# A change to a kernel

A Trainium2 kernel in raw Bass. Each change is traced through the code before it is run; then its result is given, and at the end why.

## The inputs

From the reference program:

~~~python
D_MODEL = 1024
BATCH = 1
SEQ = 256
DEPTH = 2
CTX_LEN = 256
GRID_W = 64
HEAD_DIM = 64
A_Q_HEADS = 6
A_KV_HEADS = 2
F_GROUPS = 4
F_GROUP_CH = 64
C_Q_HEADS = 6
C_KV_HEADS = 2
WINDOW = 128
Q_BLOCK = 128
ROPE_THETA = 10000.0
AXIS_ROT = HEAD_DIM // 2
D_FF = -(-8 * D_MODEL // (3 * 256)) * 256
NORM_EPS = 1e-6
NEG_INF = -1e30
Q_A_W = A_Q_HEADS * HEAD_DIM
KV_A_W = A_KV_HEADS * HEAD_DIM
F_W = F_GROUPS * F_GROUP_CH
Q_C_W = C_Q_HEADS * HEAD_DIM
KV_C_W = C_KV_HEADS * HEAD_DIM
IN_WIDTH = Q_A_W + 2 * KV_A_W + F_W + Q_C_W + 2 * KV_C_W
MIX_WIDTH = Q_A_W + F_W + Q_C_W
NEG_INF_2 = -1e30
FORCE_SCORE = 1e6
DA_HEADS = 4
DA_HEAD_DIM = 64
DA_V_DIM = 2 * DA_HEAD_DIM
SSM_HEADS = 8
SSM_HEAD_DIM = 64
SSM_D_INNER = SSM_HEADS * SSM_HEAD_DIM
SSM_GROUPS = 2
SSM_STATE = 128
SSM_CONV = 4
SSM_CHUNK = 256
SSM_CONV_CH = SSM_D_INNER + 2 * SSM_GROUPS * SSM_STATE
NSA_HEADS = 8
NSA_KV_GROUPS = 2
NSA_HEAD_DIM = 64
NSA_CMP_BLOCK = 32
NSA_CMP_STRIDE = 16
NSA_SEL_BLOCK = 64
def setup_inputs(seed=0):
    out = dict(first_inputs(seed))
    for name, value in second_inputs(seed + 1).items():
        if name != "x":
            out[name + "_2"] = value
    return out
def setup_inputs(seed=0):
    import zlib
    import numpy as np
    out = dict(_drawn_inputs(seed))
    spreads = {}
    factors = {'g_mix': 2.932,
     'q_norm': 2.96,
     'k_norm': 3.81,
     'sink': 64.0,
     'nsa_q_gain_2': 4.528,
     'nsa_k_gain_2': 5.41,
     'mla_cq_gain_2': 3.252,
     'mla_qn_gain_2': 3.255,
     'mla_qr_gain_2': 3.277,
     'mla_kn_gain_2': 3.705,
     'mla_kr_gain_2': 4.889}
    for name, (base, spread) in spreads.items():
        noise = np.random.default_rng([zlib.crc32(name.encode()), seed]).standard_normal(out[name].shape)
        drawn = base * np.exp(spread * noise) if base else spread * noise
        out[name] = jnp.asarray(drawn.astype(out[name].dtype))
    for name, factor in factors.items():
        out[name] = (out[name] * factor).astype(out[name].dtype)
    return out
~~~

## The kernel

This version passes the check below. Parts that the changes do not touch are left out, as marked.

~~~python
import math
import numpy as np
import concourse.bass as bass
from concourse import mybir
F32 = mybir.dt.float32
F32R = mybir.dt.float32r
U32 = mybir.dt.uint32
ALU = mybir.AluOpType
ACT = mybir.ActivationFunctionType
AX_X = mybir.AxisListType.X
P = 128
T = 256
NT = T // P
D = 1024
KT = D // P
HD = 64
F = 2816
FC = F // P
# ... lines 19 to 21 left out
RING = 4
# ... lines 23 to 31 left out
    at, where = 0, {}
# ... lines 33 to 51 left out
        self.sem, self.base = nc.alloc_semaphore(name), 0
    def __call__(self, n):
        return self.sem, self.base + n
    def passed(self, n):
        self.base += n
class Chain:
    def __init__(self, eng, steps):
        self.eng, self.steps = eng, steps
# ... lines 60 to 66 left out
class Program:
    def __init__(self, nc, ap):
        self.nc, self.ap = nc, ap
        def sb(name, *shape):
            return nc.alloc_sbuf_tensor(name, [P, *shape], F32)
        self.ring = sb("ring", RING, SLOT)
        self.x = sb("x_res", NT, D)
        self.ctx = sb("ctx_res", NT, D)
# ... lines 75 to 80 left out
        self.big = sb("big", 24 * T)
        self.srcH = nc.alloc_sbuf_tensor("src_hi", [P, KT, T], F32R)
        self.srcL = nc.alloc_sbuf_tensor("src_lo", [P, KT, T], F32R)
        self.actH = nc.alloc_sbuf_tensor("act_hi", [P, T], F32R)
# ... lines 85 to 87 left out
        self.wH = nc.alloc_sbuf_tensor("w_hi", [P, 3, PIECE], F32R)
        self.wL = nc.alloc_sbuf_tensor("w_lo", [P, 3, PIECE], F32R)
        self.work = sb("work", 3072)
# ... lines 91 to 94 left out
        self.xn = self.big[:, 4096:6144].rearrange("p (t d) -> p t d", t=NT)
# ... lines 96 to 107 left out
        self.trip = nc.alloc_sbuf_tensor("trip", [P, 2], mybir.dt.int32)
        self.idx = nc.alloc_sbuf_tensor("idx", [P, 8], U32)
        self.psum = nc.alloc_psum_tensor("bank", [P, 8, 512], F32)
        self.ps = [self.psum[:, i, :] for i in range(8)]
        self.slot_loaded = [Signal(nc, f"slot_loaded{i}") for i in range(RING)]
        self.dn_loaded = [Signal(nc, f"dn_loaded{i}") for i in range(RING)]
        self.slot_free = Signal(nc, "slot_free")
        self.w_hi = [Signal(nc, f"w_hi{i}") for i in range(3)]
        self.w_lo = [Signal(nc, f"w_lo{i}") for i in range(3)]
        self.w_used = [Signal(nc, f"w_used{i}") for i in range(3)]
# ... lines 118 to 122 left out
    def sig(self, name):
        if name not in self.names:
            self.names[name] = Signal(self.nc, name)
        return self.names[name]
# ... lines 127 to 134 left out
    def col(self, name, i=0, n=KT):
        a = COLS[name][0]
        return self.cols[:, a + i * n:a + i * n + n]
    def load_chunk(self, sp, stream, c, g, turn=0, wait=True):
# ... lines 139 to 154 left out
        g0, c = self.used, self.preloaded
# ... lines 156 to 183 left out
    def wait_chunk(self, pe, g, turn=0):
# ... lines 185 to 189 left out
        def _(act):
            for dst, src in jobs:
                act.dma_start(dst, src).then_inc(done.sem, 16)
            act.wait_ge(*done(16 * len(jobs)))
        @block.vector
        def _(dve):
            chain = Chain(dve, p.sig("dve_chain"))
            chain(dve.memset(p.neg_half[:], -0.5))
# ... lines 198 to 213 left out
    part = p.big[:, 0:6 * D]
# ... lines 215 to 220 left out
    g0 = p.used
# ... lines 222 to 227 left out
        def _(sp):
            p.load_stream(sp)
# ... lines 230 to 328 left out
def norm_rows(p, chain, eng, src, gains, junk, on_pool=False):
    parts, tiles, heads, n = src.shape
    first = 224 if on_pool else 0
# ... lines 332 to 335 left out
    if on_pool:
        half = n // 2
# ... lines 338 to 348 left out
    for a, k, gain in gains:
# ... lines 350 to 385 left out
class Turned:
    def __init__(self, groups, mix=None):
        self.groups, self.mix = groups, mix
        ks = [k0 + i for sources, k0 in groups for i in range(len(sources) // NT)]
# ... lines 390 to 397 left out
def normed_dve(p, dve, f, split):
    normed, squared, turned, kept_v, kept_a, hi, lo, final = front_signals(p)
# ... lines 400 to 429 left out
def normed_act(p, act, f, split, loads=()):
    normed, squared, turned, kept_v, kept_a, hi, lo, final = front_signals(p)
# ... lines 432 to 457 left out
def normed_pe(p, pe, f):
    normed, squared, turned, kept_v, kept_a, hi, lo, final = front_signals(p)
# ... lines 460 to 480 left out
    for j, (sources, _) in enumerate(f.groups):
# ... lines 482 to 496 left out
def turned_act(p, act, f, split, loads=()):
# ... lines 498 to 510 left out
def turned_dve(p, dve, f, split):
    hi, lo = p.sig("src_hi_ready"), p.sig("src_ready")
# ... lines 513 to 531 left out
def front_passed(p, f):
    normed, squared, turned, kept_v, kept_a, hi, lo, final = front_signals(p)
# ... lines 534 to 547 left out
def src_alone(p, f, loads=()):
# ... lines 549 to 551 left out
        def _(pool):
            rsqrts(p, pool, [NT] * f.stats)
        @block.vector
        def _(dve):
            normed_dve(p, dve, f, lambda q: None)
        @block.scalar
        def _(act):
            normed_act(p, act, f, lambda q: None, loads)
            end_loads(p, act, loads)
        @block.tensor
        def _(pe):
            normed_pe(p, pe, f)
# ... lines 564 to 569 left out
        def _(pe):
            for j, (sources, _) in enumerate(groups):
                if j >= 4:
                    pe.wait_ge(*(kept_a if j % 2 else kept_v)((j - 4) // 2 + 1))
                for i, s in enumerate(sources):
                    parts, w = s.shape
                    mm = pe.transpose(p.ps[j % 4][0:w, i * P:i * P + parts], s, p.ident[0:parts, 0:parts])
                mm.then_inc(turned.sem, 1)
        @block.vector
        def _(dve):
            for j in range(0, n, 2):
                sources, dst = groups[j]
                dve.wait_ge(*turned(j + 1))
                dve.tensor_copy(dst, p.ps[j % 4][0:sources[0].shape[1], 0:dst.shape[1]]).then_inc(kept_v.sem, 1)
        @block.scalar
        def _(act):
            for j in range(1, n, 2):
                sources, dst = groups[j]
                act.wait_ge(*turned(j + 1))
                act.activation(dst, p.ps[j % 4][0:sources[0].shape[1], 0:dst.shape[1]],
                               ACT.Copy).then_inc(kept_a.sem, 1)
# ... lines 591 to 612 left out
def linear(p, front, n_tok, n_feat=0, out=None, out_feat=None, residual=None, gate=None, side=None,
# ... lines 614 to 616 left out
    n, g0 = n_tok + n_feat, p.used
# ... lines 618 to 623 left out
    with nc.Block(no_gpsimd_drain=True) as block:
        @block.sync
        def _(sp):
            p.load_stream(sp)
        @block.gpsimd
        def _(pool):
            if is_norm:
                rsqrts(p, pool, [NT] * front.stats)
            if beside is not None:
                beside(pool, taken)
# ... lines 634 to 652 left out
        def _(pe):
            (normed_pe if is_norm else turned_pe)(p, pe, front)
            def product(c, k, m, start, stop):
                b = (2 * c + k // 4) % 3
                wh, wl = [v[:, b, :].rearrange("p (k n) -> p k n", k=4)[:, k % 4, :] for v in (p.wH, p.wL)]
# ... lines 658 to 744 left out
def ffn(p, front, residual, gate=None, loads=()):
    nc = p.nc
    n, g0 = FC, p.used
    GATE, UP, DOWN = 0, 1, 2
    exp_ready, half_ready, act_hi, act_ready = (p.sig("ffn_exp_ready"), p.sig("ffn_half_ready"),
# ... lines 750 to 752 left out
    a_ready, step_done = p.sig("ffn_a_ready"), p.sig("ffn_dve_step")
# ... lines 754 to 765 left out
    def at(signal, turn, k):
        return signal.sem, turn * RING + (signal.base + k)
    def piece(c, kind):
        return p.ring[:, (g0 + c) % RING, kind * PIECE:(kind + 1) * PIECE]
    with nc.Block(no_gpsimd_drain=True) as block:
        @block.sync
        def _(sp):
            p.load_stream(sp)
        @block.gpsimd
        def _(pool):
            rsqrts(p, pool, [NT])
        @block.scalar
        def _(act):
# ... lines 779 to 782 left out
            def step(c, turn):
# ... lines 784 to 805 left out
        def _(pe):
            def step(c, turn):
# ... lines 808 to 832 left out
        def _(dve):
            def lo(c, turn, kind):
                dve.wait_ge(*at(p.w_hi[kind], turn, c + 1))
                dve.tensor_tensor(p.wL[:, kind, :], piece(c, kind), p.wH[:, kind, :].bitcast(F32),
                                  ALU.subtract).then_inc(p.w_lo[kind].sem, 1)
            def step(c, turn):
# ... lines 839 to 888 left out
    S = p.work[:, 0:1024].rearrange("p (b n) -> p b n", b=2)
# ... lines 890 to 986 left out
def heads_to_T(src, first, count, dst, d=HD):
# ... lines 988 to 1009 left out
        def _(pool):
            rsqrts(p, pool, [16 if queries else 4])
        @block.vector
        def _(dve):
            norm_rows(p, Chain(dve, p.sig("dve_chain")), dve, src,
                      gains if queries else [(0, 2, gains[1][2])], p.work[:])
def cut_rows(rows, a, n):
    return [rows[:, t, a + i * P:a + i * P + P] for i in range(n) for t in range(NT)]
def block1_attention(p, proj, l, x_tokens):
# ... lines 1019 to 1030 left out
    early = 2 if x_tokens else 1
# ... lines 1032 to 1047 left out
        return sum(sink_of(i) is not None for i in range(u))
# ... lines 1049 to 1052 left out
    with p.nc.Block(no_gpsimd_drain=True) as block:
        @block.gpsimd
        def _(pool):
            for b in range(nb):
                src, t = token_rows(b)
                for g, a in enumerate((512, 1408)):
                    pool.tensor_copy(v1[:, b, 2 * g:2 * g + 2, 0:HD],
                                     src[:, t, a:a + 2 * HD].rearrange("p (k d) -> p k d", k=2)
                                     ).then_inc(v_kept.sem, 1)
            pool.memset(v1[:, 0:nb, :, HD:HD + 1], 1.0).then_inc(v_kept.sem, 1)
        @block.tensor
        def _(pe):
            def turn_job(j):
                u, kind, i = jobs[j]
# ... lines 1067 to 1074 left out
                else:
                    at = 384 if i == 0 else 1280
# ... lines 1077 to 1125 left out
        def _(act):
            def keep_turned(j):
                u, kind, i = jobs[j]
                act.wait_ge(*turned(j + 1))
                dst = qT[:, i, :] if kind == "q" else kT[:, i, 0:n]
                act.activation(dst, p.ps[6 + u % 2][:, 0:dst.shape[1]], ACT.Copy).then_inc(turn_kept.sem, 1)
            def keep_probs(u):
                if u >= 2:
                    act.wait_ge(*pv(u - 1))
                for h in range(2):
                    act.wait_ge(*pt_ready(2 * u + h + 1))
                    act.activation(PT[u % 2][:, h, 0:n], p.ps[4 + h][:, 0:n], ACT.Copy).then_inc(pt_kept.sem, 1)
# ... lines 1138 to 1156 left out
        def _(dve):
            chain = Chain(dve, p.sig("dve_chain"))
            chain(dve.tensor_scalar(p.neg_sink[:, :], p.row(ROWS1, "sink"), -1.0, None, ALU.mult))
            def maxima(u):
# ... lines 1161 to 1171 left out
                else:
# ... lines 1173 to 1175 left out
                    dve.tensor_tensor(st[:, 4:6], st[:, 2:4], ns, ALU.subtract).then_inc(negmax.sem, 1)
            def keep(u):
# ... lines 1178 to 1186 left out
                dve.tensor_tensor(proj[:, t, q_at(m):q_at(m) + P].rearrange("p (h d) -> p h d", h=2), o[:, :, 0:HD],
                                  st[:, 6:8].unsqueeze(2).broadcast_to([P, 2, HD]), ALU.mult).then_inc(done.sem, 1)
# ... lines 1189 to 1199 left out
def block1(p, first_loads, last_loads):
    x, ctx = p.x, p.ctx
    px = p.proj[:, :, 0:A_COLS]
    pc = p.projc[:]
    for l in range(2):
        adaln(p, l, first_loads if l == 0 else ())
        linear(p, Normed(x, p.scl[:, 0, 0, :], p.mod[:, 0:8, 0]), 6, out=px,
               loads=[gate_load(p, 0, 0), gate_load(p, 1, 0)])
# ... lines 1208 to 1214 left out
        linear(p, block1_mix(px), 4, residual=x, gate=p.gates[:, 0, :])
        ffn(p, Normed(x, p.scl[:, 1, 0, :], p.mod[:, 16:24, 0], banks=(0, 1, 2, 3)), x, p.gates[:, 1, :],
            loads=[gate_load(p, 0, 1)] if l == 0 else last_loads)
# ... lines 1218 to 1229 left out
        def _(act):
            for v, s in jobs:
                act.activation(s, v, ACT.Exp, scale=-1.0).then_inc(e.sem, 1)
        @block.vector
        def _(dve):
            chain = Chain(dve, p.sig("dve_chain"))
            for i, (v, s) in enumerate(jobs):
                dve.wait_ge(*e(i + 1))
                silu_rest(chain, dve, v, s)
# ... lines 1239 to 1255 left out
        def _(dve):
            chain = Chain(dve, p.sig("dve_chain"))
            lr = p.row(ROWS2, "da_lam").rearrange("p (a b d) -> p a b d", a=2, b=2)
            prod = p.work[:, 0:128].rearrange("p (a d) -> p a d", a=2)
            chain(dve.tensor_tensor(prod, lr[:, :, 0, :], lr[:, :, 1, :], ALU.mult))
            dve.tensor_reduce(p.small[:, 36:38], prod, AX_X, ALU.add).then_inc(dots_ready.sem, 1)
            dve.wait_ge(*dots_ready(1))
            dve.wait_ge(*exp_ready(1))
            chain(dve.tensor_tensor(lam, p.small[:, 38:39], p.small[:, 39:40], ALU.subtract))
            chain(dve.tensor_scalar(lam, lam, LAM_INIT, None, ALU.add))
        @block.scalar
        def _(act):
            act.wait_ge(*dots_ready(1))
            act.activation(p.small[:, 38:40], p.small[:, 36:38], ACT.Exp).then_inc(exp_ready.sem, 1)
# ... lines 1270 to 1288 left out
        def _(pool):
            rsqrts(p, pool, [4 * NT])
        @block.vector
        def _(dve):
            chain = Chain(dve, p.sig("dve_chain"))
            w = p.work[:, 1024:2048].rearrange("p (t c) -> p t c", t=NT)
            for t in range(NT):
                o = proj[:, t, 0:1024].rearrange("p (h c d) -> p h c d", h=4, c=2)
                wt = w[:, t, :].rearrange("p (h d) -> p h d", h=4)
                chain(dve.tensor_scalar(wt, o[:, :, 1, :], lam, None, ALU.mult))
                chain(dve.tensor_tensor(wt, o[:, :, 0, :], wt, ALU.subtract))
            norm_rows(p, chain, dve, heads_of(w, 0, 4, P), [(0, 4, p.row(ROWS2, "subln"))], p.work[:])
            chain(dve.tensor_scalar(proj[:, :, 0:512], w, 1.0 - LAM_INIT, None, ALU.mult))
def mamba(p):
# ... lines 1303 to 1311 left out
    def convolve(eng, chain, tiles, on_pool=False):
# ... lines 1313 to 1348 left out
        def _(pool):
            convolve(pool, pool_chain(p, pool), range(6, KT), True)
        @block.scalar
        def _(act):
            act.wait_ge(*dt_u(1))
            act.activation(ex, u, ACT.Exp).then_inc(dt_e.sem, 1)
            act.activation(neg_a[:, 0, :], p.row(ROWS2, "a_log"), ACT.Exp).then_inc(dt_e.sem, 1)
# ... lines 1356 to 1370 left out
    with nc.Block(no_gpsimd_drain=True) as block:
        @block.vector
        def _(dve):
            chain = Chain(dve, p.sig("dve_chain"))
            for t in range(NT):
                dve.tensor_copy(adw[:, t, :, :], ad[:, t, :].unsqueeze(2).broadcast_to([P, 8, P])).then_inc(wide.sem, 1)
# ... lines 1377 to 1454 left out
        def _(pool):
            rsqrts(p, pool, [2 * NT])
        @block.vector
        def _(dve):
            chain = Chain(dve, p.sig("dve_chain"))
            chain(dve.tensor_tensor(y, y, p.proj[:, :, 1536:2048], ALU.mult))
            norm_rows(p, chain, dve, heads_of(y, 0, 2, 256), [], p.work[:])
            chain(dve.tensor_tensor(y, y, p.gates[:, 1:2, 0:512].broadcast_to([P, NT, 512]), ALU.mult))
# ... lines 1463 to 1472 left out
def nsa_compress(p, w1, w2):
# ... lines 1474 to 1482 left out
    with nc.Block(no_gpsimd_drain=True) as block:
        @block.gpsimd
        def _(pool):
            rsqrts(p, pool, [2], parts=N_CMP)
        @block.vector
        def _(dve):
            chain = Chain(dve, p.sig("dve_chain"))
            for kind in range(2):
# ... lines 1491 to 1493 left out
                for g in range(2):
                    for half in range(2):
                        src = kcT[:, 2 * kind + g, 16 * half:16 * half + 16 * N_CMP]\
                            .rearrange("p (n i) -> p i n", i=16)
                        dve.tensor_tensor(flat[:, 16 * half:16 * half + 16, g, :], src,
                                          pos[:, 16 * half:16 * half + 16].unsqueeze(2)
                                          .broadcast_to([HD, 16, N_CMP]), ALU.add).then_inc(posed.sem, 1)
                dve.wait_ge(*act_exp(kind + 1))
# ... lines 1502 to 1505 left out
                dve.wait_ge(*out_ready(kind + 1))
                chain(dve.tensor_copy(ck_keep[:, kind, :, :],
                                      p.ps[1][0:N_CMP, 0:2 * HD].rearrange("p (g d) -> p g d", g=2)))
                dve.sem_inc(kept.sem, 1)
# ... lines 1510 to 1515 left out
        def _(pe):
            for kind in range(2):
                pe.wait_ge(*posed(4 * kind + 4))
# ... lines 1519 to 1522 left out
                pe.wait_ge(*act_done(kind + 1))
# ... lines 1524 to 1530 left out
        def _(act):
            for kind in range(2):
                act.wait_ge(*hid(kind + 1))
                act.activation(hsb[:, 0, :], p.ps[0][0:HD, 0:2 * N_CMP], ACT.Exp, scale=-1.0).then_inc(act_exp.sem, 1)
# ... lines 1535 to 1542 left out
        for a, n, gain, chunks in ((0, 8, p.row(ROWS2, "nsa_q"), 2), (768, 2, p.row(ROWS2, "nsa_k", 1, HD), 4),
                                   (1024, 2, p.row(ROWS2, "nsa_k", 2, HD), 5)):
# ... lines 1545 to 1583 left out
        def _(act):
            act.activation(gx, proj[:, :, 1280:1304], ACT.Exp, scale=-1.0).then_inc(gate_exp.sem, 1)
# ... lines 1586 to 1599 left out
def mla(p, w_uq, w_ukv):
# ... lines 1601 to 1606 left out
    big = p.big
# ... lines 1608 to 1610 left out
        def _(pool):
            rsqrts(p, pool, [NT, NT, NT])
        @block.vector
        def _(dve):
            chain = Chain(dve, p.sig("dve_chain"))
            for a, n, name in ((1304, 256, "cq"), (1560, 128, "ckv"), (1688, 64, "kr")):
                norm_rows(p, chain, dve, heads_of(proj, a, 1, n), [(0, 1, p.row(ROWS2, name))], p.work[:])
            rope_rows(chain, dve, heads_of(proj, 1688, 1), p.con_at(CON2, "rope_c", NT), p.con_at(CON2, "rope_s", NT),
                      p.work[:])
    turn(p, [([proj[:, t, 1304 + k * P:1304 + k * P + P] for t in range(NT)], cT[:, k, :]) for k in range(3)])
    up, kept = p.sig("mla_up"), p.sig("mla_kept")
# ... lines 1622 to 1628 left out
    with nc.Block(no_gpsimd_drain=True) as block:
        @block.gpsimd
        def _(pool):
            rsqrts(p, pool, [4 * NT, 4 * NT, 4 * NT])
        @block.tensor
        def _(pe):
            for j, (dst, pairs) in enumerate(jobs):
                for i, (a, b) in enumerate(pairs):
                    mm = pe.matmul(p.ps[j][:, 0:dst.shape[1]], a, b, start=i == 0, stop=i == len(pairs) - 1)
                mm.then_inc(up.sem, 1)
        @block.vector
        def _(dve):
            chain = Chain(dve, p.sig("dve_chain"))
            for j, (dst, _) in enumerate(jobs):
                dve.wait_ge(*up(j + 1))
# ... lines 1644 to 1662 left out
    for h in range(4):
        for t in range(NT):
            n = (t + 1) * P
            items.append(dict(qk=[(qn[:, h, t * P:t * P + P], kn[:, h, 0:n]),
                                  (qr[0:HD, h, t * P:t * P + P], kr[0:HD, 0:n])],
                              v=[kv[:, b, h * 256 + 128:h * 256 + 256] for b in range(t + 1)],
                              mask=p.con_at(CON2, "causal", NT)[:, t, 0:n], scale=192 ** -0.5,
# ... lines 1670 to 1676 stand in the diff
    top = p.small[:, 16:24]
    idx = p.small[:, 24:32]
    hot = p.small[:, 64:80].rearrange("p (t e) -> p t e", t=NT)
    iota = p.con_at(CON2, "iota")[:, 0:NE]
    tri = p.con_at(CON2, "tri", NT)
# ... lines 1682 to 1687 stand in the diff
            pe.wait_ge(*chosen(1))
            for lt in range(NT):
# ... lines 1690 to 1697 left out
        def _(act):
            for t in range(NT):
                act.wait_ge(*diff(t + 1))
                act.activation(p.small[:, 49:50], p.small[:, 48:49], ACT.Exp).then_inc(ex.sem, 1)
        @block.vector
        def _(dve):
# ... lines 1704 to 1708 left out
            for t in range(NT):
# ... lines 1710 to 1712 left out
                dve.tensor_tensor(p.small[:, 48:49], top[:, 1:2], top[:, 0:1], ALU.subtract).then_inc(diff.sem, 1)
                first, second = p.small[:, 52:60], p.small[:, 80:88]
# ... lines 1715 to 1725 left out
            dve.sem_inc(chosen.sem, 1)
# ... lines 1727 to 1735 left out
            chain(dve.tensor_copy(p.trip[:, 0:1], most))
            chain(dve.tensor_scalar(most, most, -1.0, None, ALU.add))
# ... lines 1738 to 1744 stand in the diff
    xn = p.xn
    big, work = p.big, p.work
    pick = big[:, 0:512].rearrange("p (b t s) -> p b t s", b=2, t=NT)
    pickw = big[:, 512:1024].rearrange("p (b t s) -> p b t s", b=2, t=NT)
    WT, yS = big[:, 1024:1280], big[:, 1536:2560]
# ... lines 1750 to 1791 stand in the diff
            pairs = sp.value_load(p.trip[0:1, 0:1], min_val=4, max_val=8)
            with sp.Fori(1, pairs * rounds) as rnd:
                for r in range(RING):
                    for half in range(2):
                        sp.wait_ge(p.w_lo[half].sem, rnd * RING + (p.w_lo[half].base + r - 3))
                    p.load_sides(sp, (g0 + r) % RING, (rnd % (4 * rounds)) * RING + r)
                    sp.wait_ge(p.w_lo[DOWN].sem, rnd * RING + (p.w_lo[DOWN].base + r - 5))
                    if r < 2:
                        chunk = ((rnd + (4 * rounds - 1)) % (4 * rounds)) * RING + (r + 2)
                    else:
                        chunk = (rnd % (4 * rounds)) * RING + (r - 2)
                    p.load_down(sp, (g0 + r + 2) % RING, chunk)
            for r in range(2):
                sp.wait_ge(p.w_lo[DOWN].sem, pairs * (2 * FC) + (p.w_lo[DOWN].base + r - 5))
# ... lines 1806 to 1844 stand in the diff
                    cut = slice(hf * 512, hf * 512 + 512)
                    mm = products(pe, p.ps[hf][:, :], [((p.actH[:, ts], p.actL[:, ts]), (wh[:, cut], wl[:, cut]))],
                                  k % FC == 0, k % FC == FC - 1)
                mm.then_inc(p.w_used[DOWN].sem, 1)
            def scatter(i, j, q):
# ... lines 1850 to 1957 stand in the diff
                    job = slice(j, j + 1) if isinstance(i, int) else bass.ds(i * 2 + j, 1)
                    sl, wt = p.slot[:, t, job], p.weight[:, t, job]
# ... lines 1960 to 2022 stand in the diff
    free = p.oT[:].rearrange("p k t -> p (k t)")
    w2 = free[0:HD, 1536:1664].rearrange("p (k j) -> p k j", k=2)
    w_uq = free[:, 0:1536].rearrange("p (k c) -> p k c", k=2)
    w_ukv = p.projc[:].rearrange("p t c -> p (t c)")[:, 2048:3072]
    linear(p, Normed(p.x, p.col("od_mix")), 7, out=p.proj[:, :, 0:O_COLS], beside=nsa_heads(p), loads=[
                   (w1[0], p.ap["cmp_w1"][:, 0]), (w1[1], p.ap["cmp_w1"][:, 1]), (w2, p.ap["cmp_w2"]),
                   (w_uq, p.ap["w_uq"]), (w_ukv, p.ap["w_ukv"]), (p.side[:], p.ap["router"])])
# ... lines 2030 to 2039 stand in the diff
    p.streams = [
        Stream("w_ada0", 24, KT * PC), Stream("w_in0", 6, KT * PC), Stream("w_in0", 6, KT * PC),
# ... lines 2042 to 2060 left out
        def _(sp):
            sp.dma_start(ap["out"].rearrange("(t p) d -> p t d", p=P), p.x[:]).then_inc(stored.sem, 16)
            sp.wait_ge(*stored(16))
# ... lines 2064 to 2093 left out
def kernel(**inputs):
# ... lines 2095 to 2097 left out
    arrays = {}
# ... lines 2099 to 2130 left out
    arrays["ffn_ev"] = ffn_chunks(a["ffn_w_gate_2"][0], a["ffn_w_up_2"][0], a["ffn_w_down_2"][0])
    arrays["od_in"] = chunks(a["od_w_in_2"][0], PC)
    arrays["od_out"] = chunks(a["od_w_out_2"][0], PC)
    moe_w = np.empty((NE, FC, P, SLOT), np.float32)
    sides = moe_w[:, :, :, 0:2 * PIECE].reshape(NE, FC, P, KT, 2, P)
    for i, k in enumerate(("moe_w_gate_2", "moe_w_up_2")):
        sides[:, :, :, :, i] = a[k][0].reshape(NE, KT, P, FC, P).transpose(0, 3, 2, 1, 4)
# ... lines 2138 to 2143 stand in the diff
    arrays["w_uq"] = np.ascontiguousarray(a["mla_w_uq_2"][0].reshape(2, P, 768).transpose(1, 0, 2))
    arrays["w_ukv"] = a["mla_w_ukv_2"][0]
    pos = a["nsa_cmp_pos_2"][0].transpose(2, 0, 1).reshape(HD, 64)
    arrays["cols"] = np.concatenate([
        feature_columns(a["g_mix"]), feature_columns(a["g_ffn"]), feature_columns(a["ev_norm_mix_2"][0]),
        feature_columns(a["ev_norm_ffn_2"][0]), feature_columns(a["od_norm_mix_2"][0]),
        feature_columns(a["od_norm_ffn_2"][0]),
# ... lines 2151 to 2175 left out
~~~

## The check

Each version is built for the chip and then run in the instruction-level simulator with its race detector on. The run must end, and the outputs must be finite and agree with the reference within bounds. A version can fail by a data race, a semaphore race, a deadlock, NaN or inf, wrong values, a read of memory that it has not written, or a refusal by the build. The simulator fills memory that was never written with NaN and refuses most reads of bytes that still belong to an earlier tile.

## Change 1, to the kernel above

~~~diff
--- before.py
+++ after.py
@@ -1670,7 +1670,7 @@
                               out=o[:, t, h * P:h * P + P]))
     attention(p, items)
     return o
-def route(p):
+def route(p, gain):
     nc = p.nc
     slot, weight = p.slot, p.weight
     logits = p.small[:, 0:16].rearrange("p (t e) -> p t e", t=NT)
@@ -1682,6 +1682,10 @@
     logit, diff, ex, chosen, counted, routed = (p.sig("logits"), p.sig("top_diff"), p.sig("top_exp"),
                                                 p.sig("tokens_chosen"), p.sig("tokens_counted"), p.sig("routed"))
     with nc.Block(no_gpsimd_drain=True) as block:
+        @block.gpsimd
+        def _(pool):
+            pool.tensor_tensor(p.xn, p.xn, gain.unsqueeze(1).broadcast_to([P, NT, D]),
+                               ALU.mult).then_inc(p.sig("gained").sem, 1)
         @block.tensor
         def _(pe):
             side_product(p, pe).then_inc(logit.sem, 1)
@@ -1738,7 +1742,7 @@
             dve.tensor_copy(p.trip[:, 1:2], most).then_inc(routed.sem, 1)
     for s, k in ((logit, 1), (diff, 2), (ex, 2), (chosen, 1), (counted, 1), (routed, 1)):
         s.passed(k)
-def moe(p, gain):
+def moe(p):
     nc = p.nc
     g0 = p.used
     DOWN = 2
@@ -1750,42 +1754,36 @@
     th = work[:, 0:256].rearrange("p (b t) -> p b t", b=2)
     zz = work[:, 256:512].rearrange("p (b t) -> p b t", b=2)
     aJ = work[:, 512:768].rearrange("p (b t) -> p b t", b=2)
-    hJ = work[:, 1024:2048].rearrange("p (k s) -> p k s", k=KT)
     sets = ((p.wH, p.wL), (p.wH2, p.wL2))
     th_ready, half_ready, a_ready = p.sig("moe_tanh"), p.sig("moe_half"), p.sig("moe_a_ready")
     a_turned, act_hi, act_ready = p.sig("moe_a_turned"), p.sig("moe_act_hi"), p.sig("moe_act_ready")
     picked, gathered = p.sig("pick_ready"), p.sig("tokens_gathered")
-    hJ_kept, hJ_hi, hJ_lo = p.sig("hJ_kept"), p.sig("hJ_hi"), p.sig("hJ_lo")
+    job_hi, job_lo = p.sig("job_src_hi"), p.sig("job_src_lo")
     wt_turned, wt_kept = p.sig("wt_turned"), p.sig("wt_kept")
     y_kept, scattered, added = p.sig("job_y_kept"), p.sig("scattered"), p.sig("y_added")
-    added.passed(4)
     rounds = 2 * FC // RING
-    inner = (FC - 6) // RING
-    S_BANK, G_BANK = (6, 7, 5, 6), (7, 5)
-    def at(signal, i, turn, n):
-        return signal.sem, i * (2 * FC) + turn * RING + (signal.base + n)
+    S_BANK, G_BANK = (6, 7, 6, 7), (5, 6)
+    def at(signal, i, n):
+        return signal.sem, i * (2 * FC) + (signal.base + n)
     def job_at(signal, i, per_job, n):
         return signal.sem, i * (2 * per_job) + (signal.base + n)
-    def loaded_at(signals, before, i, turn, k):
-        return signals[(g0 + k) % RING].sem, i * (16 * rounds) + turn * 16 + 16 * ((before + k) // RING + 1)
+    def loaded_at(signals, before, i, k):
+        return signals[(g0 + k) % RING].sem, i * (16 * rounds) + 16 * ((before + k) // RING + 1)
     def side_piece(k, half):
         return p.ring[:, (g0 + k) % RING, half * PIECE:(half + 1) * PIECE]
     def down_piece(k):
         return p.ring[:, (g0 + k) % RING, DOWN * PIECE:(DOWN + 1) * PIECE]
-    def walk(eng, before_last, step):
-        def job(i, b, jobs_left):
-            with eng.Fori(0, inner) as turn:
-                for r in range(RING):
-                    step(i, turn, b, 6 + r, False, jobs_left)
-            for r in range(6):
-                step(i, 0, b, FC + r, False, jobs_left)
-        for r in range(6):
-            step(0, 0, -1, FC + r, True, 2)
-        with eng.Fori(0, before_last) as i:
-            job(i, 0, 2)
-            job(i, 1, 2)
-        job(before_last, 0, 1)
-        job(before_last, 1, 0)
+    def walk(eng, between, step):
+        for r in range(FC):
+            step(0, 0, r, True, False)
+        with eng.Fori(0, between) as i:
+            for b in (1, 2):
+                for r in range(FC):
+                    step(i, b, r, False, False)
+        for r in range(FC + 3):
+            step(between, 1, r, False, True)
+    def there(r, lag, first):
+        return r - lag < FC and not (first and r < lag)
     with nc.Block(no_gpsimd_drain=True) as block:
         @block.sync
         def _(sp):
@@ -1806,39 +1804,35 @@
                 p.load_down(sp, (g0 + r + 2) % RING, NE * FC - 2 + r)
         @block.tensor
         def _(pe):
-            before_last = pe.value_load(p.trip[0:1, 1:2], min_val=3, max_val=7)
+            between = pe.value_load(p.trip[0:1, 1:2], min_val=3, max_val=7)
             def gather(i, j, part):
                 pe.wait_ge(*job_at(picked, i, 1, j + 1))
-                if j:
-                    pe.wait_ge(*job_at(hJ_kept, i, 2, 2 * j))
-                    pe.wait_ge(*job_at(added, i, 4, 4 * (j - 2) + 2 + part))
                 for k in range(4 * part, 4 * part + 4):
                     for t in range(NT):
                         mm = pe.matmul(p.ps[G_BANK[part]][:, (k % 4) * P:(k % 4) * P + P], xn[:, t, k * P:k * P + P],
                                        pick[:, j % 2, t, :], start=t == 0, stop=t == NT - 1)
                 mm.then_inc(gathered.sem, 1)
-            def turn_weights(i, j, tail):
-                pe.wait_ge(*job_at(hJ_kept, i, 2, 2 * j + (2 if tail else 4)))
+            def turn_weights(i, j):
                 for t in range(NT):
                     mm = pe.transpose(p.ps[5][:, t * P:t * P + P], pickw[:, j % 2, t, :], p.ident[:, :])
                 mm.then_inc(wt_turned.sem, 1)
-            def up(i, turn, k):
+            def up(i, k):
                 hs = slice((k // FC % 2) * P, (k // FC % 2) * P + P)
                 for half in range(2):
                     wh, wl = [v[:, half, :].rearrange("p (k n) -> p k n", k=4) for v in sets[k % 2]]
-                    pe.wait_ge(*at(p.w_lo[half], i, turn, k + 1))
+                    pe.wait_ge(*at(p.w_lo[half], i, k + 1))
                     mm = products(pe, p.ps[2 + k % 2][:, 0:2 * P],
                                   [((p.srcH[:, 4 * half + q, hs], p.srcL[:, 4 * half + q, hs]),
                                     (wh[:, q, :], wl[:, q, :])) for q in range(4)], half == 0, half == 1)
                     mm.then_inc(p.w_used[half].sem, 1)
-            def turn_act(i, turn, k, early):
-                pe.wait_ge(*at(a_ready, i, turn, k + 1))
+            def turn_act(i, k, early):
+                pe.wait_ge(*at(a_ready, i, k + 1))
                 if not early:
-                    pe.wait_ge(*at(act_ready, i, turn, k))
+                    pe.wait_ge(*at(act_ready, i, k))
                 pe.transpose(p.ps[4][:, 0:P], aJ[:, k % 2, :], p.ident[:, :]).then_inc(a_turned.sem, 1)
-            def down(i, turn, k):
-                pe.wait_ge(*at(act_ready, i, turn, k + 1))
-                pe.wait_ge(*at(p.w_lo[DOWN], i, turn, k + 1))
+            def down(i, k):
+                pe.wait_ge(*at(act_ready, i, k + 1))
+                pe.wait_ge(*at(p.w_lo[DOWN], i, k + 1))
                 wh, wl = [v[:, DOWN, :] for v in sets[k % 2]]
                 ts = slice((k % 2) * P, (k % 2) * P + P)
                 for hf in range(2):
@@ -1850,108 +1844,93 @@
                 if q == 0:
                     pe.wait_ge(*job_at(y_kept, i, 1, j + 1))
                     pe.wait_ge(*job_at(wt_kept, i, 1, j + 1))
-                    pe.wait_ge(*job_at(added, i, 4, 4 * j))
-                if q == 3:
-                    pe.wait_ge(*job_at(added, i, 4, 4 * j + 1))
+                if q >= 2:
+                    pe.wait_ge(*job_at(added, i, 4, 4 * j + q - 1))
                 t, hf = q // 2, q % 2
                 pe.matmul(p.ps[S_BANK[q]][:, :], WT[:, t * P:t * P + P], yS[:, hf * 512:hf * 512 + 512],
                           start=True, stop=True).then_inc(scattered.sem, 1)
-            def step(i, turn, b, r, first, jobs_left):
+            def step(i, b, r, first, last):
                 k = b * FC + r
-                tail = jobs_left == 0 and r >= FC
-                if r == FC and not tail:
-                    pe.wait_ge(*job_at(hJ_lo, i, 2, 2 * (b + 1) + 2))
-                if not tail:
-                    if not (first and r < FC + 2):
-                        pe.wait_ge(*at(a_ready, i, turn, k - 1))
-                    up(i, turn, k)
-                if not (first and r < FC + 1) and not (tail and r > FC):
-                    turn_act(i, turn, k - 1, first and r == FC + 1)
-                if r == FC + 2 and not first and not tail:
-                    pe.wait_ge(*job_at(y_kept, i, 1, b + 1))
-                if not (first and r < FC + 2) and not (tail and r > FC + 1):
-                    down(i, turn, k - 2)
-                if r == FC + 1 and not first:
-                    turn_weights(i, b, tail)
-                if r == FC + 2 and not first:
-                    for q in range(3):
+                if r == 0:
+                    pe.wait_ge(*job_at(job_lo, i, 2, 2 * b + 2))
+                if r < FC:
+                    if not (first and r < 2):
+                        pe.wait_ge(*at(a_ready, i, k - 1))
+                    up(i, k)
+                if there(r, 1, first):
+                    turn_act(i, k - 1, first and r == 1)
+                if r == 2 and not first:
+                    pe.wait_ge(*job_at(y_kept, i, 1, b))
+                if there(r, 2, first):
+                    down(i, k - 2)
+                if r == 1 and not first:
+                    turn_weights(i, b - 1)
+                if 4 <= r < 8 and not first:
+                    scatter(i, b - 1, r - 4)
+                if 10 <= r < 12 and not last:
+                    if not first:
+                        pe.wait_ge(*job_at(added, i, 4, 4 * b - 1))
+                    gather(i, b + 1, r - 10)
+                if r == FC + 2:
+                    turn_weights(i, b)
+                    for q in range(4):
                         scatter(i, b, q)
-                if r == FC + 3 and not first:
-                    scatter(i, b, 3)
-                if r >= FC + 4 and jobs_left == 2:
-                    gather(i, b + 2, r - FC - 4)
+            pe.wait_ge(*p.sig("gained")(1))
             gather(0, 0, 0)
             gather(0, 0, 1)
-            walk(pe, before_last, step)
+            walk(pe, between, step)
         @block.scalar
         def _(act):
-            before_last = act.value_load(p.trip[0:1, 1:2], min_val=3, max_val=7)
-            def keep_job(i, j):
-                for part in range(2):
-                    act.wait_ge(*job_at(hJ_kept, i, 2, 2 * j + part + 1))
-                    act.activation(p.srcH[:, 4 * part:4 * part + 4, (j % 2) * P:(j % 2) * P + P],
-                                   hJ[:, 4 * part:4 * part + 4, :], ACT.Copy).then_inc(hJ_hi.sem, 1)
+            between = act.value_load(p.trip[0:1, 1:2], min_val=3, max_val=7)
+            def keep_job(i, j, part):
+                act.wait_ge(*job_at(gathered, i, 2, 2 * j + part + 1))
+                act.activation(p.srcH[:, 4 * part:4 * part + 4, (j % 2) * P:(j % 2) * P + P],
+                               p.ps[G_BANK[part]][:, :].rearrange("p (k s) -> p k s", k=4),
+                               ACT.Copy).then_inc(job_hi.sem, 1)
             def keep_output(i, j):
-                act.wait_ge(*at(p.w_used[DOWN], i, 0, (j + 1) * FC))
+                act.wait_ge(*at(p.w_used[DOWN], i, (j + 1) * FC))
                 for hf in range(2):
                     ins = act.activation(yS[:, hf * 512:hf * 512 + 512], p.ps[hf][:, :], ACT.Copy)
                 ins.then_inc(y_kept.sem, 1)
                 act.wait_ge(*job_at(wt_turned, i, 1, j + 1))
                 act.activation(WT, p.ps[5][:, 0:T], ACT.Copy).then_inc(wt_kept.sem, 1)
-            def step(i, turn, b, r, first, jobs_left):
+            def step(i, b, r, first, last):
                 k = b * FC + r
-                tail = jobs_left == 0 and r >= FC
-                if r == FC and not tail:
-                    keep_job(i, b + 1)
                 def hi_side(half):
                     if half == 0:
-                        act.wait_ge(*loaded_at(p.slot_loaded, g0, i, turn, k))
-                    act.wait_ge(*at(p.w_used[half], i, turn, k - 1))
+                        act.wait_ge(*loaded_at(p.slot_loaded, g0, i, k))
+                    act.wait_ge(*at(p.w_used[half], i, k - 1))
                     act.activation(sets[k % 2][0][:, half, :], side_piece(k, half), ACT.Copy).then_inc(p.w_hi[half].sem, 1)
-                if not tail:
+                if r < FC:
                     hi_side(0)
                 m = k - 2
-                mid = not (first and r < FC + 2) and not (tail and r > FC + 1)
-                if mid:
-                    act.wait_ge(*at(p.w_used[1], i, turn, m + 1))
+                if there(r, 2, first):
+                    act.wait_ge(*at(p.w_used[1], i, m + 1))
                     act.activation(th[:, m % 2, :], p.ps[2 + m % 2][:, 0:P], ACT.Tanh, scale=0.5).then_inc(th_ready.sem, 1)
-                if not tail:
+                if r < FC:
                     hi_side(1)
                 m = k - 3
-                if not (first and r < FC + 3) and not (tail and r > FC + 2):
-                    act.wait_ge(*at(a_turned, i, turn, m + 1))
-                    act.wait_ge(*at(p.w_used[DOWN], i, turn, m - 1))
+                if there(r, 3, first):
+                    act.wait_ge(*at(a_turned, i, m + 1))
+                    act.wait_ge(*at(p.w_used[DOWN], i, m - 1))
                     act.activation(p.actH[:, (m % 2) * P:(m % 2) * P + P], p.ps[4][:, 0:P], ACT.Copy).then_inc(act_hi.sem, 1)
-                if r == FC + 3 and not first:
+                if r == 3 and not first:
+                    keep_output(i, b - 1)
+                if 12 <= r < 14 and not last:
+                    keep_job(i, b + 1, r - 12)
+                m = k - 2
+                if there(r, 2, first):
+                    act.wait_ge(*loaded_at(p.dn_loaded, 0, i, m))
+                    act.wait_ge(*at(p.w_used[DOWN], i, m - 1))
+                    act.activation(sets[m % 2][0][:, DOWN, :], down_piece(m), ACT.Copy).then_inc(p.w_hi[DOWN].sem, 1)
+                if r == FC + 2:
                     keep_output(i, b)
-                m = k - 2
-                if mid:
-                    act.wait_ge(*loaded_at(p.dn_loaded, 0, i, turn, m))
-                    act.wait_ge(*at(p.w_used[DOWN], i, turn, m - 1))
-                    act.activation(sets[m % 2][0][:, DOWN, :], down_piece(m), ACT.Copy).then_inc(p.w_hi[DOWN].sem, 1)
-            walk(act, before_last, step)
-        @block.gpsimd
-        def _(pool):
-            before_last = pool.value_load(p.trip[0:1, 1:2], min_val=3, max_val=7)
-            def keep_job(i, j):
-                for part in range(2):
-                    pool.wait_ge(*job_at(hJ_hi, i, 2, 2 * j + part + 1))
-                    ks, ss = slice(4 * part, 4 * part + 4), slice((j % 2) * P, (j % 2) * P + P)
-                    pool.tensor_tensor(p.srcL[:, ks, ss], hJ[:, ks, :], p.srcH[:, ks, ss].bitcast(F32),
-                                       ALU.subtract).then_inc(hJ_lo.sem, 1)
-            def step(i, turn, b, r, first, jobs_left):
-                m = b * FC + r - 2
-                tail = jobs_left == 0 and r >= FC
-                if r == FC and not tail:
-                    keep_job(i, b + 1)
-                if not (first and r < FC + 2) and not (tail and r > FC + 1):
-                    pool.wait_ge(*at(p.w_hi[DOWN], i, turn, m + 1))
-                    wh, wl = [v[:, DOWN, :] for v in sets[m % 2]]
-                    pool.tensor_tensor(wl, down_piece(m), wh.bitcast(F32), ALU.subtract).then_inc(p.w_lo[DOWN].sem, 1)
-            walk(pool, before_last, step)
+            for part in range(2):
+                keep_job(0, 0, part)
+            walk(act, between, step)
         @block.vector
         def _(dve):
-            before_last = dve.value_load(p.trip[0:1, 1:2], min_val=3, max_val=7)
+            between = dve.value_load(p.trip[0:1, 1:2], min_val=3, max_val=7)
             iota = p.con_at(CON2, "iota")
             def make_pick(i, j):
                 for t in range(NT):
@@ -1960,63 +1939,62 @@
                     dve.tensor_scalar(pick[:, j % 2, t, :], iota, sl, None, ALU.is_equal)
                     ins = dve.tensor_scalar(pickw[:, j % 2, t, :], iota, sl, wt, ALU.is_equal, ALU.mult)
                 ins.then_inc(picked.sem, 1)
-            def keep_gathered(i, j):
-                for part in range(2):
-                    dve.wait_ge(*job_at(gathered, i, 2, 2 * j + part + 1))
-                    ks = slice(4 * part, 4 * part + 4)
-                    dve.tensor_tensor(hJ[:, ks, :], p.ps[G_BANK[part]][:, :].rearrange("p (k s) -> p k s", k=4),
-                                      gain[:, ks].unsqueeze(2).broadcast_to([P, 4, P]), ALU.mult).then_inc(hJ_kept.sem, 1)
+            def keep_rest(i, j, part):
+                dve.wait_ge(*job_at(job_hi, i, 2, 2 * j + part + 1))
+                ks, ss = slice(4 * part, 4 * part + 4), slice((j % 2) * P, (j % 2) * P + P)
+                dve.tensor_tensor(p.srcL[:, ks, ss], p.ps[G_BANK[part]][:, :].rearrange("p (k s) -> p k s", k=4),
+                                  p.srcH[:, ks, ss].bitcast(F32), ALU.subtract).then_inc(job_lo.sem, 1)
             def add_scattered(i, j, q):
                 t, hf = q // 2, q % 2
                 x = p.x[:, t, hf * 512:hf * 512 + 512]
                 dve.wait_ge(*job_at(scattered, i, 4, 4 * j + q + 1))
                 dve.tensor_tensor(x, x, p.ps[S_BANK[q]][:, :], ALU.add).then_inc(added.sem, 1)
-            def step(i, turn, b, r, first, jobs_left):
+            def step(i, b, r, first, last):
                 k = b * FC + r
-                tail = jobs_left == 0 and r >= FC
-                if r == FC and not tail:
-                    if not first:
-                        dve.wait_ge(*job_at(hJ_lo, i, 2, 2 * (b + 1)))
-                    keep_gathered(i, b + 1)
-                def lo_side(half):
-                    wh, wl = [v[:, half, :] for v in sets[k % 2]]
-                    dve.wait_ge(*at(p.w_hi[half], i, turn, k + 1))
-                    dve.tensor_tensor(wl, side_piece(k, half), wh.bitcast(F32), ALU.subtract).then_inc(p.w_lo[half].sem, 1)
-                if not tail:
-                    lo_side(0)
+                def lo(m, piece, kind):
+                    wh, wl = [v[:, kind, :] for v in sets[m % 2]]
+                    dve.wait_ge(*at(p.w_hi[kind], i, m + 1))
+                    dve.tensor_tensor(wl, piece, wh.bitcast(F32), ALU.subtract).then_inc(p.w_lo[kind].sem, 1)
+                if r < FC:
+                    lo(k, side_piece(k, 0), 0)
                 m = k - 2
-                mid = not (first and r < FC + 2) and not (tail and r > FC + 1)
                 bank = p.ps[2 + m % 2]
-                if mid:
-                    dve.wait_ge(*at(th_ready, i, turn, m + 1))
+                if there(r, 2, first):
+                    dve.wait_ge(*at(th_ready, i, m + 1))
                     dve.scalar_tensor_tensor(out=zz[:, m % 2, :], in0=th[:, m % 2, :], scalar=1.0, in1=bank[:, 0:P],
                                              op0=ALU.add, op1=ALU.mult).then_inc(half_ready.sem, 1)
-                if not tail:
-                    lo_side(1)
-                if mid:
-                    dve.wait_ge(*at(half_ready, i, turn, m + 1))
-                    if not (first and m < 2):
-                        dve.wait_ge(*at(a_turned, i, turn, m - 1))
+                if r < FC:
+                    lo(k, side_piece(k, 1), 1)
+                if there(r, 2, first):
+                    dve.wait_ge(*at(half_ready, i, m + 1))
+                    if not (first and r < 4):
+                        dve.wait_ge(*at(a_turned, i, m - 1))
                     dve.scalar_tensor_tensor(out=aJ[:, m % 2, :], in0=zz[:, m % 2, :], scalar=0.5, in1=bank[:, P:2 * P],
                                              op0=ALU.mult, op1=ALU.mult).then_inc(a_ready.sem, 1)
                 m = k - 3
-                if not (first and r < FC + 3) and not (tail and r > FC + 2):
+                if there(r, 3, first):
                     ts = slice((m % 2) * P, (m % 2) * P + P)
-                    dve.wait_ge(*at(act_hi, i, turn, m + 1))
+                    dve.wait_ge(*at(act_hi, i, m + 1))
                     dve.tensor_tensor(p.actL[:, ts], p.ps[4][:, 0:P], p.actH[:, ts].bitcast(F32),
                                       ALU.subtract).then_inc(act_ready.sem, 1)
-                if r == FC + 3 and jobs_left == 2:
+                if 5 <= r < 9 and not first:
+                    add_scattered(i, b - 1, r - 5)
+                if r == 9 and not last:
                     if not first:
-                        dve.wait_ge(*job_at(wt_turned, i, 1, b + 1))
-                    make_pick(i, b + 2)
-                if r == FC + 4 and not first:
-                    for q in range(3):
+                        dve.wait_ge(*job_at(wt_turned, i, 1, b))
+                    make_pick(i, b + 1)
+                if 13 <= r < 15 and not last:
+                    keep_rest(i, b + 1, r - 13)
+                m = k - 2
+                if there(r, 2, first):
+                    lo(m, down_piece(m), DOWN)
+                if r == FC + 2:
+                    for q in range(4):
                         add_scattered(i, b, q)
-                if r == FC + 5 and not first:
-                    add_scattered(i, b, 3)
-            dve.sem_inc(added.sem, 4)
             make_pick(0, 0)
-            walk(dve, before_last, step)
+            for part in range(2):
+                keep_rest(0, 0, part)
+            walk(dve, between, step)
     p.end_stream()
 def odd_layer(p):
     w1 = [v.rearrange("p a d -> p (a d)")[0:HD, :].rearrange("p (i j) -> p i j", i=32) for v in (p.gates[:], p.ctx[:])]
@@ -2030,10 +2008,10 @@
     nsa(p, w1, w2)
     o = mla(p, w_uq, w_ukv)
     linear(p, Turned([(cut_rows(p.proj, 0, 2), 0), (cut_rows(p.proj, 2 * P, 2), 2), (cut_rows(o, 0, 2), 4),
-                      (cut_rows(o, 2 * P, 2), 6)]), 4, residual=p.x, split=True)
+                      (cut_rows(o, 2 * P, 2), 6)]), 4, residual=p.x, split=True, loads=[(p.ctx[:, 0, :], p.ap["od_ffn"].broadcast_to([P, D]))])
     src_alone(p, Normed(p.x, p.col("od_ffn")))
-    route(p)
-    moe(p, p.col("od_ffn"))
+    route(p, p.ctx[:, 0, :])
+    moe(p)
 def build(nc, ap, dbg=None, upto=None):
     p = Program(nc, ap)
     dense = SLOT
@@ -2138,6 +2116,7 @@
     moe_w[:, :, :, 0:2 * PIECE] = sides.reshape(NE, FC, P, 2 * PIECE)
     moe_w[:, :, :, 2 * PIECE:] = a["moe_w_down_2"][0].reshape(NE, FC, P, D)
     arrays["moe"] = moe_w.reshape(NE * FC, P, SLOT)
+    arrays["od_ffn"] = a["od_norm_ffn_2"].reshape(1, D)
     arrays["router"] = np.ascontiguousarray(a["moe_router_2"][0].reshape(KT, P, NE).transpose(1, 0, 2))
     arrays["cmp_w1"] = np.ascontiguousarray(a["nsa_cmp_w1_2"][0].reshape(2, 32, HD, HD).transpose(2, 0, 1, 3))
     arrays["cmp_w2"] = np.ascontiguousarray(a["nsa_cmp_w2_2"][0].transpose(1, 0, 2))
~~~

### Trace

1. The hunks.
   - `route` takes `gain`. Pool multiplies `p.xn` (`big[:, 4096:6144]`) in place by it and raises `gained`.
   - `moe` loses `gain`, `hJ`, three hJ signals, `added.passed(4)` and the Pool body. It gains `job_hi` and `job_lo`, `S_BANK = (6, 7, 6, 7)` and `G_BANK = (5, 6)`.
   - `at` and `loaded_at` lose `turn`. `walk` becomes one first job, `between` pairs (b = 1, 2), then a last job of FC + 3 steps.
   - PE, Act and DVE steps are rescheduled, and the DOWN low part moves from Pool to DVE.
   - `odd_layer` loads `od_ffn` into `p.ctx[:, 0, :]`. The host adds the array.

2. The new gain row. The host writes `reshape(1, D)`, and the DMA repeats it over 128 partitions. A repeated source is allowed by the Trainium skill, "DMA: Bandwidth & Descriptors". The load rides on the out-projection's `loads=`. `w1[1]` also lives in `p.ctx`, but its reader `nsa` comes before. Could `o` from `mla` lie in `p.ctx`? Its declaration is among the lines left out, so this stays open. The completion wait inside `linear` is also left out, though the same `loads` route serves the gates.

3. Pool's multiply. All operands are SBUF F32: [P, 2, 1024] by [P, 1, 1024] broadcast. Its source comes from `src_alone`, one block earlier. The block has `no_gpsimd_drain=True`, so the multiply may outlive it. The only reader of `xn` in `moe` is `gather`, and `pe.wait_ge(*p.sig("gained")(1))` stands before the first. `side_product` appears to use the already turned sources; its body is left out. Picks, `WT` and `yS` end at column 2560, below 4096. Act's first write to a source waits on `gathered`, so it is behind Pool too.

4. Job count. With `between` = 3, jobs are 0, then 1 to 6, then 7: eight, equal to `pairs` = 4 times 2. `at` adds 44 per i. At i = 1, b = 1, r = 0, k is 22 and the true index is 66 = 44 + 22. The last job has i = 3: 132 + 22 = 154 = 7·22. Ring slots repeat because 44 is divisible by 4, and `loaded_at` adds 16·11 per pair. Set and source parity hold because 22 and the pair stride are even. In the pairs, with `between` = 3, `make_pick(i, b + 1)` reads column 2i + 2 or 2i + 3, at most 7. No tail is dropped: up ends at r = 21, turn at 22, down at 23, act-low at 24 = FC + 2.

5. Prologue. DVE makes pick 0 (picked = 1), and PE gathers to banks 5 and 6 (gathered 1, 2). Act writes `srcH` (job_hi 1, 2), DVE writes `srcL` (job_lo 1, 2), and PE at r = 0 waits for 2. DVE waits on job_hi before reading the bank that Act read, so there is no Act/DVE collision. Each DVE subtraction has one PSUM input.

6. Bank 5. `turn_weights(b - 1)` at r = 1 follows the wait job_lo ≥ 2b + 2, so both gather readers are finished. `gather(b + 1, 0)` at r = 10 follows scatter 0's wait on wt_kept, so the `WT` copy is finished. The tail turn at FC + 2 follows the preceding wt_kept wait at r = 4.

7. Bank 6. Scatter 0 follows job_lo. Scatter 2 waits added ≥ 4j + 1, which is the q = 0 addition. Gather part 1 waits added ≥ 4b − 1. For b = 1 that is 3, the q = 2 addition of job 0. Without the removed offset of 4 the numbers agree with plain counts.

8. Bank 7. Scatter 3 waits 4j + 2, the q = 1 addition. Scatter 1 has no `added` wait of its own; is the previous job's q = 3 addition finished? That addition stands at DVE r = 8, before `keep_rest` at r = 13 and 14, and PE waits for the latter's job_lo at r = 0. DVE is a strict FIFO. Its later completion carries the earlier one, since the next op does not start until the pipe empties, in the Trainium skill's "VectorE: DVE Perf Modes".

9. The last job has no gather, so tail scatter 0 lacks the 4b − 1 wait. The bank 6 reader is the q = 2 addition at DVE r = 7, and bank 7's is at r = 8. From r = 10 on PE's `up` waits `a_ready` k − 1, from DVE r = 10, past both. The tail turn and scatters follow. The `x` slices updated again are covered by the same chain, because DVE waits `scattered`.

10. Deadlock around r = 2. PE waits y_kept before the new job's first down. Act's `keep_output` at r = 3 needs the previous job's last down and the weight turn, both at PE r = 1. Before it, Act r = 3 needs ups 0 and 1 and turn 0, also PE r ≤ 1. PE's `turn_act` at r = 2 wants a_ready and act_ready from DVE r = 3. These need only the Act operations before `keep_output`, and DVE's DOWN lows through r = 2 need only Act r = 2. No cycle.

11. Scatter and additions. PE r = 4 needs DVE r = 5 up to `actL`, and the addition comes after that line, so DVE can wait for scatter 0 there. PE r = 6 needs addition 0, already placed at DVE r = 5. Additions 1 to 3 trail their scatters by one step each.

12. Gather. DVE picks at r = 9 after wt_turned ≥ b, issued at PE r = 1. PE r = 10 needs Act and DVE through r = 11 only. Act's wait for gathered is at r = 12, after tanh and `actH`. PE r = 11 needs Act r = 12 only before that wait. DVE r = 13 follows Act r = 12. This closes without a circle.

13. Overwrites. `srcH` half (b + 1) % 2 was read by job b − 1, and `hi_side` at r = 12 already waited for later ups. `pick` reuse has wt_turned. `WT` and `yS` are rewritten after w_used[DOWN] reaches (j + 1)·22, issued after the older scatters. DVE's DOWN low waits w_hi, whose Act writer waited for down m − 2. SP still counts w_lo[DOWN] one per chunk, so reuse of six-back down slots stays exact.

14. Values. The gain now multiplies before the one-hot gather instead of after it, the same product per token and feature. Host index d matches column d of `xn`. The high/low split reads the same bank twice with no write between.

15. Every traced chain closes. The riskiest new access is the tail scatter into bank 6, closed by `pe.wait_ge(*at(a_ready, i, k - 1))` together with DVE order. What remains open is the unseen placement of `o` against `p.ctx`. The forecast is a pass.

Verdict before the run: it passes the check (chance of passing: 82 in 100).

### Result

The version passed the check. It also gave the right result on a Trainium2 chip.

## Why change 1 passed

A near version failed with a data race:

~~~text
RaceCondition: Single-core race (core 0)
READ(big) without proper synchronization with prior op WRITE(big) which is Pool instruction #182, but this READ is only synchronized with Pool instructions through #181.
Prior Instruction I-15370 :  PL TensorTensor out=[dt.float32@big_set+4096:[[6144, 128], [1, 2048]]] in=[dt.float32@big_set+4096:[[6144, 128], [1, 2048]], dt.float32@ctx_res_set:[[2048, 128], [0, 2], [1, 1024]]] op=AluOpType.mult  update:S[gained]++1
[cut]
~~~

From that version to this one:

~~~diff
--- before.py
+++ after.py
@@ -1876,4 +1876,5 @@
                     for q in range(4):
                         scatter(i, b, q)
+            pe.wait_ge(*p.sig("gained")(1))
             gather(0, 0, 0)
             gather(0, 0, 1)
~~~

The easiest place to break is the hand-off of `p.xn` between blocks. In `route`, Pool multiplies `p.xn` in place and ends with `.then_inc(p.sig("gained").sem, 1)`. The block is opened with `no_gpsimd_drain=True`, and no other printed wait names this instruction. In `moe`, `gather` reads `xn[:, t, k * P:k * P + P]` as a matmul operand.

The line that keeps it right is `pe.wait_ge(*p.sig("gained")(1))`, which stands before `gather(0, 0, 0)`. The signal is new, its base is 0 and it is raised once, so 1 is the full count. The later gathers follow on the same PE queue.

The near version differs only by this line. Its message names Pool instruction #182, I-15370, the multiply over `big_set+4096`, which updates `S[gained]++1`. A READ of `big` is synchronized with Pool only through #181. The message does not print the reader; it is likely the first `gather` matmul. `make_pick`'s signal orders PE behind DVE, not behind Pool.

The rule is that a cross-engine dependency with no drain of the producer's engine between needs a wait on a semaphore that covers the producer. It comes from the Trainium skill, "Trainium Architecture — The Big Picture", and the message confirms it. The near version on a chip: not run.

The trace in hindsight. The forecast was right. Step 3 decided it: it named the missing drain, the reader `gather` and the `gained` wait. Step 15 ranked the tail scatter as riskier; the near run broke at the access of step 3.

Step 8 gives a false reason: "the next op does not start until the pipe empties". The page it cites limits this: "A next op that is not held starts earlier", and the gap is "not" a data-visibility fence. The code has addition q = 3 at DVE r = 8, before `keep_rest` at r = 13 and 14, so scatter 1 rests on DVE's in-order queue. The runs show no fault there.

Steps 2 and 3 rested on left-out lines: the placement of `o`, the completion wait of the load, and `side_product`. The pass shows no conflict over them in the run.

To carry over. When a change adds an in-place Pool rewrite of a buffer in a block that ends without a Pool drain or a Pool wait for that instruction, check that the next block's reader on another engine waits for a semaphore that covers it before its first read.
